# Row-major causal scores in the HGRN mix, with the S5 halves and gate projections redistributed over the head loop

A Trainium2 kernel in Tile, reviewed for correctness before it was run.

## The reference

~~~python
import math
import jax, jax.numpy as jnp
from jax import lax
import numpy as np
D_MODEL = 1024
BATCH = 1
SEQ = 1024
DEPTH = 1
N_META = 16
SSM_WIDTH = 1024
SSM_GROUP = 16
SSM_GROUPS = SSM_WIDTH // SSM_GROUP
SSM_STATE = 64
DT_MIN = 1e-3
DT_MAX = 1e-1
HGRN_WIDTH = 1024
HGRN_HEAD_DIM = 128
HGRN_HEADS = HGRN_WIDTH // HGRN_HEAD_DIM
HGRN_CHUNK = 16
D_FF = 2816
CONV_WIDTH = 3
EPS = 1e-6
IN_COLS = SSM_WIDTH + 4 * HGRN_WIDTH + 2 * D_MODEL
kernel_name = 'hybrid_s5_hgrn2_gated_merge_block'
def rmsnorm(x, g):
    xf = x.astype(jnp.float32)
    y = xf * lax.rsqrt(jnp.mean(xf * xf, axis=-1, keepdims=True) + EPS)
    return (y * g.astype(jnp.float32)).astype(x.dtype)
def _complex_affine_combine(e1, e2):
    a1r, a1i, b1r, b1i = e1
    a2r, a2i, b2r, b2i = e2
    ar = a1r * a2r - a1i * a2i
    ai = a1r * a2i + a1i * a2r
    br = a2r * b1r - a2i * b1i + b2r
    bi = a2r * b1i + a2i * b1r + b2i
    return ar, ai, br, bi
def s5_mixer(u, lam_re, lam_im, log_dt, b_re, b_im, c_re, c_im, d_skip, w_glu):
    bsz, L, _ = u.shape
    uf = u.astype(jnp.float32).reshape(bsz, L, SSM_GROUPS, SSM_GROUP)
    lr = lam_re.astype(jnp.float32)
    li = lam_im.astype(jnp.float32)
    dt = jnp.exp(log_dt.astype(jnp.float32))[:, None]
    mag = jnp.exp(lr * dt)
    ab_re = mag * jnp.cos(li * dt)
    ab_im = mag * jnp.sin(li * dt)
    den = lr * lr + li * li
    nr = ab_re - 1.0
    coef_re = (nr * lr + ab_im * li) / den
    coef_im = (ab_im * lr - nr * li) / den
    br = b_re.astype(jnp.float32)
    bi = b_im.astype(jnp.float32)
    bb_re = coef_re[..., None] * br - coef_im[..., None] * bi
    bb_im = coef_re[..., None] * bi + coef_im[..., None] * br
    v_re = jnp.einsum('blgh,gph->blgp', uf, bb_re)
    v_im = jnp.einsum('blgh,gph->blgp', uf, bb_im)
    a_re = jnp.broadcast_to(ab_re[None, None], (1, L, SSM_GROUPS, SSM_STATE))
    a_im = jnp.broadcast_to(ab_im[None, None], (1, L, SSM_GROUPS, SSM_STATE))
    _, _, s_re, s_im = lax.associative_scan(_complex_affine_combine, (a_re, a_im, v_re, v_im), axis=1)
    y = (jnp.einsum('blgp,ghp->blgh', s_re, c_re.astype(jnp.float32))
         - jnp.einsum('blgp,ghp->blgh', s_im, c_im.astype(jnp.float32))
         + d_skip.astype(jnp.float32).reshape(SSM_GROUPS, SSM_GROUP) * uf)
    y = jax.nn.gelu(y.reshape(bsz, L, SSM_WIDTH)).astype(u.dtype)
    return y * jax.nn.sigmoid(y @ w_glu)
def hgrn2_mixer(q, f_logit, i_in, og, lb, norm_g):
    bsz, L, _ = q.shape
    n_chunks = L // HGRN_CHUNK
    def heads(t):
        return t.reshape(bsz, n_chunks, HGRN_CHUNK, HGRN_HEADS, HGRN_HEAD_DIM).transpose(1, 0, 3, 2, 4)
    lbf = lb.astype(jnp.float32)
    f = lbf + (1.0 - lbf) * jax.nn.sigmoid(f_logit.astype(jnp.float32))
    log_f = jnp.log(f)
    qh = heads(q.astype(jnp.float32))
    kh = heads(1.0 - f)
    vh = heads(i_in.astype(jnp.float32))
    cum = jnp.cumsum(heads(log_f), axis=3)
    q_in = qh * jnp.exp(cum)
    k_in = kh * jnp.exp(-cum)
    k_out = kh * jnp.exp(cum[..., -1:, :] - cum)
    chunk_decay = jnp.exp(cum[..., -1, :])
    causal = jnp.tril(jnp.ones((HGRN_CHUNK, HGRN_CHUNK), dtype=bool))
    def chunk_step(state, xs):
        qi, ki, ko, v, dec = xs
        scores = jnp.where(causal, jnp.einsum('bhtd,bhsd->bhts', qi, ki), 0.0)
        o = jnp.einsum('bhts,bhsv->bhtv', scores, v) + jnp.einsum('bhtd,bhdv->bhtv', qi, state)
        state = dec[..., None] * state + jnp.einsum('bhsd,bhsv->bhdv', ko, v)
        return state, o
    init = jnp.zeros((bsz, HGRN_HEADS, HGRN_HEAD_DIM, HGRN_HEAD_DIM), jnp.float32)
    _, o = lax.scan(chunk_step, init, (q_in, k_in, k_out, vh, chunk_decay))
    o = o.transpose(1, 0, 3, 2, 4).reshape(bsz, L, HGRN_HEADS, HGRN_HEAD_DIM)
    o = o * lax.rsqrt(jnp.mean(o * o, axis=-1, keepdims=True) + EPS) * norm_g.astype(jnp.float32)
    o = o.reshape(bsz, L, HGRN_WIDTH).astype(q.dtype)
    return o * jax.nn.silu(og)
def causal_dwconv(u, w, b):
    L = u.shape[1]
    up = jnp.pad(u, ((0, 0), (CONV_WIDTH - 1, 0), (0, 0)))
    out = b
    for j in range(CONV_WIDTH):
        out = out + up[:, j:j + L, :] * w[j]
    return out
def setup_inputs(seed: int = 0) -> dict:
    key = jax.random.key(seed)
    ks = jax.random.split(key, 24)
    f32 = jnp.float32
    def nrm(k, shape, scale):
        return jax.random.normal(k, shape, f32) * scale
    n_idx = jnp.arange(SSM_STATE, dtype=f32)
    return {
        'x': nrm(ks[0], (BATCH, SEQ, D_MODEL), 1.0),
        'meta_tokens': nrm(ks[1], (N_META, D_MODEL), 1.0),
        'mix_norm_g': 1.0 + nrm(ks[2], (DEPTH, D_MODEL), 0.02),
        'w_in': nrm(ks[3], (DEPTH, D_MODEL, IN_COLS), D_MODEL ** -0.5),
        'ssm_lambda_re': -0.5 + nrm(ks[4], (DEPTH, SSM_GROUPS, SSM_STATE), 0.01),
        'ssm_lambda_im': math.pi * n_idx + nrm(ks[5], (DEPTH, SSM_GROUPS, SSM_STATE), 0.01),
        'ssm_log_dt': jax.random.uniform(ks[6], (DEPTH, SSM_GROUPS), f32, math.log(DT_MIN), math.log(DT_MAX)),
        'ssm_b_re': nrm(ks[7], (DEPTH, SSM_GROUPS, SSM_STATE, SSM_GROUP), (2 * SSM_GROUP) ** -0.5),
        'ssm_b_im': nrm(ks[8], (DEPTH, SSM_GROUPS, SSM_STATE, SSM_GROUP), (2 * SSM_GROUP) ** -0.5),
        'ssm_c_re': nrm(ks[9], (DEPTH, SSM_GROUPS, SSM_GROUP, SSM_STATE), SSM_STATE ** -0.5),
        'ssm_c_im': nrm(ks[10], (DEPTH, SSM_GROUPS, SSM_GROUP, SSM_STATE), SSM_STATE ** -0.5),
        'ssm_d': nrm(ks[11], (DEPTH, SSM_WIDTH), 1.0),
        'ssm_w_glu': nrm(ks[12], (DEPTH, SSM_WIDTH, SSM_WIDTH), SSM_WIDTH ** -0.5),
        'w_ssm_proj': nrm(ks[13], (DEPTH, SSM_WIDTH, D_MODEL), SSM_WIDTH ** -0.5),
        'hgrn_lb_logits': nrm(ks[14], (DEPTH + 1, HGRN_WIDTH), 0.1),
        'hgrn_norm_g': 1.0 + nrm(ks[15], (DEPTH, HGRN_HEAD_DIM), 0.02),
        'w_hgrn_proj': nrm(ks[16], (DEPTH, HGRN_WIDTH, D_MODEL), HGRN_WIDTH ** -0.5),
        'w_out': nrm(ks[17], (DEPTH, D_MODEL, D_MODEL), D_MODEL ** -0.5),
        'ffn_norm_g': 1.0 + nrm(ks[18], (DEPTH, D_MODEL), 0.02),
        'w_up': nrm(ks[19], (DEPTH, D_MODEL, 2 * D_FF), D_MODEL ** -0.5),
        'conv_w': nrm(ks[20], (DEPTH, CONV_WIDTH, 2 * D_FF), CONV_WIDTH ** -0.5),
        'conv_b': nrm(ks[21], (DEPTH, 2 * D_FF), 0.01),
        'w_down': nrm(ks[22], (DEPTH, D_FF, D_MODEL), D_FF ** -0.5),
        'final_norm_g': 1.0 + nrm(ks[23], (D_MODEL,), 0.02),
    }
def reference(x, meta_tokens, mix_norm_g, w_in, ssm_lambda_re, ssm_lambda_im, ssm_log_dt,
              ssm_b_re, ssm_b_im, ssm_c_re, ssm_c_im, ssm_d, ssm_w_glu, w_ssm_proj,
              hgrn_lb_logits, hgrn_norm_g, w_hgrn_proj, w_out, ffn_norm_g, w_up, conv_w,
              conv_b, w_down, final_norm_g):
    bsz = x.shape[0]
    meta = jnp.broadcast_to(meta_tokens.astype(x.dtype)[None], (bsz, N_META, D_MODEL))
    h = jnp.concatenate([meta, x], axis=1)
    lower_bounds = jnp.cumsum(jax.nn.softmax(hgrn_lb_logits.astype(jnp.float32), axis=0), axis=0)
    o1 = SSM_WIDTH
    o2 = o1 + HGRN_WIDTH
    o3 = o2 + HGRN_WIDTH
    o4 = o3 + HGRN_WIDTH
    o5 = o4 + HGRN_WIDTH
    o6 = o5 + D_MODEL
    for l in range(DEPTH):
        z = rmsnorm(h, mix_norm_g[l])
        p = z @ w_in[l]
        y_a = s5_mixer(p[..., :o1], ssm_lambda_re[l], ssm_lambda_im[l], ssm_log_dt[l],
                       ssm_b_re[l], ssm_b_im[l], ssm_c_re[l], ssm_c_im[l], ssm_d[l], ssm_w_glu[l])
        y_b = hgrn2_mixer(p[..., o1:o2], p[..., o2:o3], p[..., o3:o4], p[..., o4:o5],
                          lower_bounds[l], hgrn_norm_g[l])
        merged = (jax.nn.sigmoid(p[..., o5:o6]) * (y_a @ w_ssm_proj[l])
                  + jax.nn.sigmoid(p[..., o6:]) * (y_b @ w_hgrn_proj[l]))
        h = h + merged @ w_out[l]
        z = rmsnorm(h, ffn_norm_g[l])
        u = causal_dwconv(z @ w_up[l], conv_w[l], conv_b[l])
        h = h + (jax.nn.silu(u[..., :D_FF]) * u[..., D_FF:]) @ w_down[l]
    return rmsnorm(h[:, N_META:], final_norm_g)
_drawn_inputs = setup_inputs
def setup_inputs(seed=0):
    import zlib
    import numpy as np
    out = dict(_drawn_inputs(seed))
    spreads = {}
    factors = {'mix_norm_g': 3.572,
     'ssm_lambda_re': 64.0,
     'ssm_lambda_im': 25.256,
     'ssm_log_dt': 25.84,
     'ssm_b_re': 36.152,
     'ssm_b_im': 35.768,
     'ssm_c_re': 35.968,
     'ssm_c_im': 35.872,
     'hgrn_norm_g': 8.0,
     'ffn_norm_g': 12.265,
     'conv_b': 23.195,
     'final_norm_g': 8.447}
    for name, (base, spread) in spreads.items():
        noise = np.random.default_rng([zlib.crc32(name.encode()), seed]).standard_normal(out[name].shape)
        drawn = base * np.exp(spread * noise) if base else spread * noise
        out[name] = __import__('jax').numpy.asarray(drawn.astype(out[name].dtype))
    for name, factor in factors.items():
        out[name] = (out[name] * factor).astype(out[name].dtype)
    return out
~~~

## The kernel before

This version passed the check below.

Parts that the change does not touch are left out, as marked.

~~~python
import math
from contextlib import ExitStack
import concourse.bass as bass
import concourse.tile as tile
from concourse import mybir
from concourse.masks import make_identity
from concourse._compat import with_exitstack
F32 = mybir.dt.float32
F32R = mybir.dt.float32r
I32 = mybir.dt.int32
U8 = mybir.dt.uint8
BF16 = mybir.dt.bfloat16
AF = mybir.ActivationFunctionType
ALU = mybir.AluOpType
MUL, ADD, SUB, MAX, MIN = ALU.mult, ALU.add, ALU.subtract, ALU.max, ALU.min
DRAM = bass.MemoryType.DRAM
PSUM = bass.MemoryType.PSUM
P = 128
D = 1024
NK = D // P
NM = 16
NT = D + NM
T0 = 14
N1 = NT - T0
FF = 2816
NF = FF // P
EPS = 1e-6
TC = 8
NC = NT // TC
NTL = [(0, 344), (344, 344), (688, 352)]
N1L = [(0, 342), (342, 342), (684, 342)]
HB = 528
NJ0 = 4
NHH = 12
KN = 640
NGATE = (3, 1, 1, 1, 1, 1, 1, 1, 6)
NWARM = 9
MAGIC = 12582912.0
LOG2E = 1.4426950408889634
LN2H = 0.693145751953125
LN2L = 1.42860682030941723212e-6
PI2A = 6.28125
PI2B = 0.0019340515136718750
PI2C = 2.0 * math.pi - 6.28125 - 0.0019340515136718750
@with_exitstack
def block_kernel(
    ctx: ExitStack, tc: tile.TileContext, xt, wi, wglu, wssm, whgrn, wout, wup, wdn,
    g1, g2, gf, lbl, hgn, cw, cb, lre, lim, ldt, bj, bp, cp, dd, out,
):
    nc = tc.nc
    WQ = nc.sync
    V, S, G, PE, SY = nc.vector, nc.scalar, nc.gpsimd, nc.tensor, nc.sync
    def tt(e, o, a, b, op):
        e.tensor_tensor(out=o, in0=a, in1=b, op=op)
    def ts(e, o, a, s1, op0, s2=None, op1=None):
        if op1 is None:
            e.tensor_scalar(out=o, in0=a, scalar1=s1, scalar2=None, op0=op0)
        else:
            e.tensor_scalar(out=o, in0=a, scalar1=s1, scalar2=s2, op0=op0, op1=op1)
    def stt(e, o, a, s, b, op0, op1):
        e.scalar_tensor_tensor(out=o, in0=a, scalar=s, in1=b, op0=op0, op1=op1)
    def act(o, i, f, **kw):
        S.activation(out=o, in_=i, func=f, **kw)
    def scan(o, a, b, init, op0, op1):
        V.tensor_tensor_scan(out=o, data0=a, data1=b, initial=init, op0=op0, op1=op1)
    def bc(ap, ax, shape):
        return ap.unsqueeze(ax).to_broadcast(shape)
    const = ctx.enter_context(tc.tile_pool(name="const", bufs=1))
    wpool = ctx.enter_context(tc.tile_pool(name="wpool", bufs=2))
    psums = [tc.alloc_tile_pool(name="psum1", bufs=1, space=PSUM)]
    dram = ctx.enter_context(tc.tile_pool(name="dram", bufs=1, space=DRAM))
    def cst(shape, name, dt=F32):
        return const.tile(shape, dt, name=name)
    def pj():
        return psums[-1].tile([P, 512], F32, tag="pj", name="pj", bufs=7 if len(psums) == 1 else 3)
    def sm():
        return psums[-1].tile([P, 512], F32, tag="sm", name="sm", bufs=1 if len(psums) == 1 else 5)
    phase1 = ExitStack()
    phase1.enter_context(tc.manual_schedule())
    ident = cst([P, P], "ident")
    make_identity(nc, ident)
    ones1 = cst([P, 1], "ones1")
    G.memset(ones1, 1.0)
    g1s, g2s = cst([P, NK], "g1s"), cst([P, NK], "g2s")
    SY.dma_start(g1s, g1)
    def rsqrt(y, v, t, h):
# ... lines 87 to 89 left out
        for _ in range(3):
            tt(V, t, y, y, MUL)
            tt(V, t, t, h, MUL)
            stt(V, y, t, 1.5, y, ADD, MUL)
    def token_rstd(acc, n, dst, pool):
        nt = (n + P - 1) // P
        last = n - (nt - 1) * P
        ps = sm()
        for i in range(nt):
            m = min(P, n - P * i)
            for j, a in enumerate(acc):
                PE.matmul(
                    ps[:m, i : i + 1], a[:, P * i : P * i + m], ones1, start=(j == 0), stop=(j == len(acc) - 1)
                )
        v, y, t, h = (pool.tile([P, 9], F32, name=f"tr{j}_{n}", tag=f"tr{j}") for j in range(4))
# ... lines 105 to 109 left out
        for b in range(0, n, 512):
            w = min(512, n - b)
            ps = sm()
            for i in range(b // P, (b + w + P - 1) // P):
                m = min(P, n - P * i)
                o = P * i - b
                PE.matmul(
                    ps[:, o : o + m], y[:m, i : i + 1].to_broadcast([m, P]), ident[:m, :m], start=True, stop=True
                )
            S.copy(out=dst[:, b : b + w], in_=ps[:, :w])
            yield
    def step(g, n=1):
        for _ in range(n):
            next(g, None)
    def load_raw(src):
        raw = wpool.tile([P, NK, P], F32, tag="wr", name="wr")
# ... lines 126 to 129 left out
    def split_w(raw):
        hi = wpool.tile([P, NK, P], F32R, tag="wh", name="wh")
        lo = wpool.tile([P, NK, P], F32R, tag="wl", name="wl")
        S.copy(out=hi, in_=raw)
        tt(V, lo, raw, hi.bitcast(F32), SUB)
        return hi, lo
    def proj_tile(hl, ah, al, off, s, l):
# ... lines 137 to 139 left out
        for k in range(NK):
            for w, x in ((hi, ah), (hi, al), (lo, ah)):
                PE.matmul(
                    ps[:, :l], w[:, k, :], x[:, k, off + s : off + s + l], start=(n == 0), stop=(n == 3 * NK - 1)
                )
# ... lines 145 to 154 left out
    slot_a = tc.alloc_tile_pool(name="slot_a", bufs=1, side="right")
    ah = slot_a.tile([P, NK, NT], F32R, name="ah")
    al = slot_a.tile([P, NK, NT], F32R, name="al")
    u_d = [dram.tile([P, TC, NC], F32, name=f"u_d{b}") for b in range(NK)]
    y_d = [dram.tile([P, TC, NC - 1], F32, name=f"y_d{b}") for b in range(NK)]
    yb_d = [dram.tile([P, N1], F32, name=f"yb_d{b}") for b in range(NK)]
    ga_d = [dram.tile([P, N1], F32, name=f"ga_d{b}") for b in range(2 * NK)]
    t_d = [dram.tile([P, 32, NC], F32, name=f"t_d{i}") for i in range(3)]
    ap_d = dram.tile([TC, 2, 64, 64], F32, name="ap_d")
    s5c = tc.alloc_tile_pool(name="s5c", bufs=1)
    XK = s5c.tile([P, 64, 9], F32, name="XK")
    YK = s5c.tile([P, 64, 9], F32, name="YK")
    X2 = s5c.tile([P, 64], F32, name="X2")
    Y2 = s5c.tile([P, 64], F32, name="Y2")
    r8 = s5c.tile([P, 64], F32, name="r8")
    mV = s5c.tile([P, HB], BF16, name="mV")
    mC = s5c.tile([P, HB], BF16, name="mC")
    mE = s5c.tile([P, HB], BF16, name="mE")
    cmask = s5c.tile([P, P], U8, name="cmask")
    lbs = s5c.tile([P, 2, NK], F32, name="lbs")
    c0 = s5c.tile([P, NK], F32, name="c0")
    c1 = s5c.tile([P, NK], F32, name="c1")
    hgh = s5c.tile([P, 1], F32, name="hgh")
    dds = s5c.tile([16, 64], F32, name="dds")
    p1 = tc.alloc_tile_pool(name="p1", bufs=1, side="right")
    p0 = tc.alloc_tile_pool(name="p0", bufs=1)
    accs = [p0.tile([P, NT], F32, name=f"acc{i}") for i in range(2)]
    rstd = p0.tile([P, NT], F32, name="rstd")
    def masks():
        for m, starts in ((mV, [(0, 32)]), (mC, []), (mE, [(31, 32)])):
            G.memset(m, 0.0)
            for a, st in starts:
                G.memset(m[:, 0:512].rearrange("p (a b) -> p a b", b=st)[:, :, a : a + 1], 1.0)
        G.memset(mV[:, 512:513], 1.0)
        G.memset(mV[:, 16:528].rearrange("p (a b) -> p a b", b=128)[:, :, 0:1], 1.0)
        G.memset(mC[:, 0:1], 1.0)
        G.memset(mC[:, 16:528].rearrange("p (a b) -> p a b", b=128)[:, :, 0:1], 1.0)
        G.memset(mE[:, 16:528].rearrange("p (a b) -> p a b", b=128)[:, :, 127:128], 1.0)
        G.memset(mE[:, 15:16], 1.0)
        cmf = p1.tile([P, P], F32, name="cmf")
        G.memset(cmf, 1.0)
        for r in range(4):
            R = slice(32 * r, 32 * r + 32)
            G.affine_select(
                out=cmf[R, 0:32], in_=cmf[R, 0:32], pattern=[[1, 32]], compare_op=ALU.is_ge, fill=0.0, base=0,
                channel_multiplier=-1,
            )
        V.tensor_copy(out=cmask, in_=cmf)
    def small_consts():
        SY.dma_start(lbs, lbl)
        SY.dma_start(hgh, hgn)
        SY.dma_start(dds, dd)
        yield
        ts(V, hgh, hgh, 0.5, MUL)
        df = p1.tile([P, NK], F32, name="lbdf")
        tt(V, df, lbs[:, 0, :], lbs[:, 1, :], SUB)
        act(df, df, AF.Tanh, scale=0.5)
        ts(V, df, df, 0.5, MUL, 0.5, ADD)
        ts(V, c0, df, 0.5, MUL, 0.5, ADD)
# ... lines 214 to 221 left out
    def s5_params():
        W = 160
        def pt(name):
            return p1.tile([P, W], F32, name=name)
        EP = p1.tile([P, 8, 2, 32], F32, name="EP")
# ... lines 227 to 232 left out
        def exp_(o, x):
            ts(V, x, x, -87.0, MAX, 88.0, MIN)
            ts(V, n, x, LOG2E, MUL, MAGIC, ADD)
            ts(V, n, n, -MAGIC, ADD)
            stt(V, r, n, -LN2H, x, MUL, ADD)
            stt(V, r, n, -LN2L, r, MUL, ADD)
            cs = [1.0 / math.factorial(i) for i in range(8)]
            ts(V, q, r, cs[7], MUL)
            for i in range(6, 0, -1):
                stt(V, q, q, cs[i], r, ADD, MUL)
            ts(V, q, q, 1.0, ADD)
            ts(V, r.bitcast(I32), n, 127.0, ADD, 8388608.0, MUL)
# ... lines 245 to 254 left out
        for c in (PI2A, PI2B, PI2C):
            stt(V, th, n, -c, th, MUL, ADD)
        ts(V, th, th, 0.5, MUL)
        h2, sn, cs = pt("h2"), pt("sn"), pt("cs")
# ... lines 259 to 262 left out
        for i in range(5, 0, -1):
            stt(V, sn, sn, sc[i], h2, ADD, MUL)
        stt(V, sn, sn, 1.0, th, ADD, MUL)
        yield
        ts(V, cs, h2, cc[7], MUL)
        for i in range(6, 0, -1):
            stt(V, cs, cs, cc[i], h2, ADD, MUL)
        ts(V, cs, cs, 1.0, ADD)
        stt(V, q, sn, 2.0, cs, MUL, MUL)
        tt(V, sn, sn, sn, MUL)
        ts(V, cs, sn, -2.0, MUL, 1.0, ADD)
        sn = q
        yield
        L2, L1, L3 = slice(0, 64), slice(64, 128), slice(128, 160)
        e = [(cs[:, L3], sn[:, L3])]
        w1, w2 = h2[:, 0:32], h2[:, 32:64]
        for i in range(10):
            c, s = e[-1]
            if i < 2:
                nx = p1.tile([P, 2, 32], F32, name=f"ex{i}")
# ... lines 283 to 287 left out
            tt(V, oc, w1, w2, SUB)
            stt(V, os_, c, 2.0, s, MUL, MUL)
            tt(V, w1, oc, oc, MUL)
            tt(V, w2, os_, os_, MUL)
# ... lines 292 to 301 left out
        pw = p1.tile([P, 2, 9, W], F32, name="pw")
        t1 = p1.tile([P, 4, W], F32, name="pt1")
        t2 = p1.tile([P, 4, W], F32, name="pt2")
# ... lines 305 to 309 left out
        for m in (1, 2, 4):
            br = bc(pw[:, 0, m, :], 1, [P, m, W])
            bi = bc(pw[:, 1, m, :], 1, [P, m, W])
            cmul(
                V, pw[:, 0, m + 1 : 2 * m + 1, :], pw[:, 1, m + 1 : 2 * m + 1, :], pw[:, 0, 1 : m + 1, :],
# ... lines 315 to 333 left out
        LO, HI = slice(0, 64), slice(64, 128)
# ... lines 335 to 347 left out
        apw = p1.tile([64, 2, TC, 64], F32, name="apw")
# ... lines 349 to 355 left out
    def s5_tables(EP, a, e):
        tC = tb.tile([P, 16, NC], F32, name=f"tC{a}")
        tS = tb.tile([P, 16, NC], F32, name=f"tS{a}")
        t1 = tb.tile([P, 16, 32], F32, name=f"t1{a}")
        t2 = tb.tile([P, 16, 32], F32, name=f"t2{a}")
# ... lines 361 to 386 left out
    uts = [p1.tile([P, TC, NC], F32, tag="ut", name="ut", bufs=3) for _ in range(2)]
# ... lines 388 to 394 left out
    def w3(pool, n):
        return [pool.tile([P, NK, P], d, tag=t, name=t, bufs=n) for t, d in (("wr", F32), ("wh", F32R), ("wl", F32R))]
# ... lines 397 to 400 left out
    xrs = [p0.tile([P, NT], F32, name=f"xr{k}") for k in range(NK)]
# ... lines 402 to 417 left out
    def square(k):
        on_pool = k in (0, 2, 4)
        a = accs[0 if on_pool else 1]
        d = a if k < 2 else p0.tile([P, NT], F32, tag="sq", name="sq", bufs=2)
# ... lines 422 to 491 left out
    for i in (2, 3):
        uts.append(p1.tile([P, TC, NC], F32, tag="ut", name="ut", bufs=3))
# ... lines 494 to 501 left out
    hpa = tc.alloc_tile_pool(name="hpa", bufs=1, reuse_waits="tile")
    tb = tc.alloc_tile_pool(name="tb", bufs=1, side="right")
    step(consts)
    for b in range(4, NK):
        if b > 4:
            hl = load_w(wi[b])
        ut = p1.tile([P, TC, NC], F32, tag="ut", name="ut", bufs=3)
# ... lines 509 to 515 left out
    def full(h, name):
        return hps[h % 2].tile([P, NT + 1], F32, tag="hf", name=name, bufs=4)
    def half(name):
        return hps[1].tile([P, HB], F32, tag="hh", name=name, bufs=NHH)
    def ev_copy(dst):
        def f(ps, s, l):
            S.copy(out=dst[:, s : s + l], in_=ps)
        return f
    def ev_tanh(dst):
# ... lines 525 to 527 left out
    def hgrn_proj_in(h, st):
        vT, f, q, gt = (full(h, n) for n in ("vT", "f", "q", "gt"))
        st.extend((q, f, vT, gt))
        def ev_silu(ps, s, l):
            th = hpa.tile([P, 342], F32, tag="hs", name="th", bufs=3)
            act(th, ps, AF.Tanh, scale=0.5)
            S.copy(out=gt[:, s : s + l], in_=ps)
            stt(V, gt[:, s : s + l], th, 1.0, gt[:, s : s + l], ADD, MUL)
        yield from proj_steps(wi[24 + h], ah, al, 0, NTL, ev_copy(vT))
        yield from proj_steps(wi[16 + h], ah, al, 0, NTL, ev_tanh(f))
# ... lines 538 to 540 left out
        yield from proj_steps(wi[32 + h], ah, al, T0, N1L, ev_silu)
    def chunks(ap):
        return ap.rearrange("p (n b) -> p n b", n=4)
    def o_norm(po, n, m, gt, cols, carry_o0=None):
        ss = hps[1].tile([P, 4], F32, tag="n0", name="ss", bufs=2)
# ... lines 546 to 548 left out
        y, t, hh = (hps[1].tile([P, 4], F32, tag=f"n{j}", name=f"n{j}", bufs=2) for j in (1, 2, 3))
        ts(V, ss[:m, :n], ss[:m, :n], 1.0 / P, MUL, EPS, ADD)
        rsqrt(y[:m, :n], ss[:m, :n], t[:m, :n], hh[:m, :n])
        on = half("on")
        tt(
            V, on[:m, : n * P].rearrange("p (n b) -> p n b", n=n), po[:m, : n * P].rearrange("p (n b) -> p n b", n=n),
            bc(y[:m, :n], 2, [m, n, P]), MUL,
        )
        def fin():
            pb = sm()
            for i in range(n):
                PE.transpose(pb[:, i * m : (i + 1) * m], on[:m, i * P : (i + 1) * P], ident[:m, :m])
            g = gt[:, cols : cols + n * m]
            stt(V, g, pb[:, : n * m], hgh, g, MUL, MUL)
        return fin
    def hgrn_mix(h, hh, carry, q, f, vT, gt):
        if True:
            x0 = 512 * hh
            fx = f[:, x0 : x0 + HB]
            k, Vp, Wp, Cp = half("k"), half("V"), half("W"), half("C")
# ... lines 569 to 572 left out
            vtok = half("vtok")
            pv = sm()
            for n in range(4):
                PE.transpose(pv[:, n * P : (n + 1) * P], vT[:, x0 + 16 + n * P : x0 + 16 + (n + 1) * P], ident)
            S.copy(out=vtok[:, 0:512], in_=pv)
            yield
            q4 = q[:, x0 + 2 : x0 + 514].rearrange("p (a b) -> p a b", b=32)
            V4 = Vp[:, 16:528].rearrange("p (a b) -> p a b", b=32)
            W4 = Wp[:, 16:528].rearrange("p (a b) -> p a b", b=32)
            Rt, Qb, ko = half("R"), half("Qb"), half("ko")
            R4 = Rt[:, 0:512].rearrange("p (a b) -> p a b", b=32)
            Q4 = Qb[:, 0:512].rearrange("p (a b) -> p a b", b=32)
            V.reciprocal(out=R4[:, :, 0:16], in_=W4[:, :, 0:16])
            V.reciprocal(out=R4[:, :, 16:32], in_=V4[:, :, 16:32])
            K6 = Kb[:, 0 : 4 * KN].rearrange("p (n i w) -> p n i w", n=4, w=160)
            def by32(ap):
                return ap.rearrange("p (n i w) -> p n i w", n=4, w=32)
            tt(V, K6[:, :, :, 0:32], by32(k[:, 0:512]), by32(Wp[:, 0:512]), MUL)
            K4 = Kb[:, 16 : 16 + 4 * KN].rearrange("p (n e) -> p n e", n=4)
            V3 = chunks(Vp[:, 16:528])
            for i in (1, 2, 3):
                w = 32 * i - 16
# ... lines 595 to 597 left out
                )
            ko3 = chunks(ko[:, 0:512])
            tt(
                V, ko3[:, :, 0:112], K4[:, :, 384 : 384 + 112], V3[:, :, 127:128].to_broadcast([P, 4, 112]), MUL,
            )
            tt(V, ko3[:, :, 112:128], chunks(k[:, 16:528])[:, :, 112:128], chunks(Wp[:, 16:528])[:, :, 112:128], MUL)
            yield
            tt(V, K6[:, :, :, 32:48], by32(k[:, 16:528])[:, :, :, 16:32], by32(Rt[:, 0:512])[:, :, :, 16:32], MUL)
            tt(V, Q4[:, :, 0:16], q4[:, :, 0:16], R4[:, :, 0:16], MUL)
            tt(V, Q4[:, :, 16:32], q4[:, :, 16:32], V4[:, :, 16:32], MUL)
            pk = sm()
            nn = 4 if hh == 0 else 3
            for n in range(nn):
                PE.transpose(pk[:, n * P : (n + 1) * P], ko[:, n * P : (n + 1) * P], ident)
            kot = half("kot")
            S.copy(out=kot[:, : nn * P], in_=pk[:, : nn * P])
            if hh == 0:
                m0 = hps[1].tile([P, 4], F32, tag="m0", name="m0", bufs=1)
                V.reciprocal(out=m0[:, 0:2], in_=Wp[:, 14:16])
                tt(V, m0[:, 2:4], m0[:, 0:2], q[:, 0:2], MUL)
                p0 = sm()
                PE.transpose(p0[:16, 0:P], vT[:, 0:16], ident)
                PE.transpose(p0[:16, P : 2 * P], Kb[:, 0:16], ident)
                PE.matmul(p0[:16, 2 * P : 2 * P + 2], Kb[:, 0:16], m0[:, 2:4], start=True, stop=True)
                vk0 = hps[1].tile([16, 2 * P], F32, tag="vk0", name="vk0", bufs=1)
                S.copy(out=vk0, in_=p0[:16, 0 : 2 * P])
                s0 = hps[1].tile([16, 2], F32, tag="s0", name="s0", bufs=1)
                tt(V, s0, p0[:16, 2 * P : 2 * P + 2], m16, MUL)
                po0 = sm()
                PE.matmul(po0[:, P : 2 * P], vk0[:, P : 2 * P], vk0[:, 0:P], start=True, stop=True)
                PE.matmul(po0[:2, 0:P], s0, vk0[:, 0:P], start=True, stop=True)
            yield
            pp = sm()
            for n in range(nn):
                PE.matmul(
                    pp[:, n * P : (n + 1) * P], kot[:, n * P : (n + 1) * P], vtok[:, n * P : (n + 1) * P], start=True,
                    stop=True,
                )
            St = half("St")
            if hh == 0:
                S.copy(out=St[:, 0:P], in_=po0[:, P : 2 * P])
                o_norm(po0, 1, 2, gt, 0)()
            else:
                V.tensor_copy(out=St[:, 0:P], in_=carry)
            for n in range(nn):
                dst = carry if n == 3 else St[:, (n + 1) * P : (n + 2) * P]
                x = 16 + n * P + 127
                stt(V, dst, St[:, n * P : (n + 1) * P], Cp[:, x : x + 1], pp[:, n * P : (n + 1) * P], MUL, ADD)
            tt(V, Cp[:, 16:528], Cp[:, 16:528], q[:, x0 + 2 : x0 + 514], MUL)
            psc = sm()
            for n in range(4):
                for i in range(4):
                    e = 16 + KN * n + 128 * i
                    m = 32 * (i + 1)
                    PE.matmul(
                        psc[:m, n * P + 32 * i : n * P + 32 * i + 32], Kb[:, e : e + m],
                        Qb[:, n * P + 32 * i : n * P + 32 * i + 32], start=True, stop=True,
                    )
            sT = sTs[hh]
            for r in range(4):
                R = slice(32 * r, 32 * r + 32)
                w = P - 32 * r
                V.copy_predicated(
                    out=sT[R, :, 32 * r : P], mask=bc(cmask[R, 0:w], 1, [32, 4, w]),
                    data=psc[R, :].rearrange("p (n b) -> p n b", n=4)[:, :, 32 * r : P],
                )
            yield
            po = sm()
            for n in range(4):
                c = slice(n * P, (n + 1) * P)
                PE.matmul(po[:, c], sT[:, n, :], vtok[:, c], start=True, stop=False)
                PE.matmul(po[:, c], Cp[:, 16 + n * P : 16 + (n + 1) * P], St[:, c], start=False, stop=True)
            fin = o_norm(po, 4, P, gt, 2 + x0)
            yield
            fin()
        if hh == 1:
            SY.dma_start(yb_d[h], gt[:, 0:N1])
    def s5_half(hb):
        b, gs = hb // 2, hb % 2
        g0 = 8 * b + 4 * gs
        c0_ = 64 * gs
        Ct = sp.tile([P, 4, NC], F32, tag="ct", name="Ct")
        St = sp.tile([P, 4, NC], F32, tag="st", name="St")
        rows = slice(64 * gs, 64 * gs + 64)
        for dst, i, r in ((Ct, 0, 0), (Ct, 0, 64), (St, 1, 0), (St, 2, 64)):
            SY.dma_start(dst[r : r + 64], t_d[i][rows, 4 * b : 4 * b + 4, :])
        U = sp.tile([P, 4, NC], F32, tag="run", name="U", bufs=4)
        for g in range(4):
            SY.dma_start(U[:, g, :], u_d[b][c0_ + 16 * g : c0_ + 16 * g + 16].rearrange("h j c -> j h c"))
        Av = sp.tile([P, 2, 256], F32, tag="pt", name="Av", bufs=3)
        Bv = sp.tile([P, 2, 256], F32, tag="pt", name="Bv", bufs=3)
# ... lines 689 to 696 left out
        W = sp.tile([P, 4, 2, 64], F32, tag="w", name="W")
        t1 = sp.tile([P, 4, 64], F32, tag="ptmp", name="t1", bufs=2)
        t2 = sp.tile([P, 4, 64], F32, tag="ptmp", name="t2", bufs=2)
        A = [Av[:, ri, :].rearrange("p (g x) -> p g x", g=4) for ri in range(2)]
        B = [Bv[:, ri, :].rearrange("p (g x) -> p g x", g=4) for ri in range(2)]
        cmul(V, W[:, :, 0, :], W[:, :, 1, :], A[0], A[1], B[0], B[1], t1, t2)
        bl = sp.tile([P, 2, 4, 16], F32, tag="bl", name="bl")
        cl = sp.tile([P, 2, 4, 16], F32, tag="cl", name="cl")
        SY.dma_start(bl, bp[:, :, g0 : g0 + 4, :])
        SY.dma_start(cl, cp[:, :, g0 : g0 + 4, :])
        Vk = sp.tile([P, 4, 9, 16], F32, tag="vk", name="Vk")
        vt = sp.tile([P, 4, 9, 16], F32, tag="pt", name="vt", bufs=3)
        gg = slice(g0, g0 + 4)
        sh = [P, 4, 9, 16]
        tt(V, Vk, cl[:, 0].unsqueeze(2).to_broadcast(sh), XK[:, gg, :].unsqueeze(3).to_broadcast(sh), MUL)
# ... lines 712 to 717 left out
        yield
        pk = sm()
        for g in range(4):
            PE.matmul(
                pk[:16, g * P : (g + 1) * P], bl[:, 0, g, :], Vk[:, g, 0:8, :].rearrange("p k h -> p (k h)"), start=True,
                stop=True,
            )
        kt = sp.tile([16, 4, P], F32, tag="pt", name="kt", bufs=3)
        S.copy(out=kt, in_=pk[:16, :].rearrange("p (g x) -> p g x", g=4))
        di = sp.tile([16, 4, 16], F32, tag="di", name="di")
        tt(V, di, bc(ident[:16, :16], 1, [16, 4, 16]), dds[:, g0 : g0 + 4].unsqueeze(2).to_broadcast([16, 4, 16]), MUL)
        tt(V, kt[:, :, 0:16], kt[:, :, 0:16], di, ADD)
        KT = KTs[0]
# ... lines 731 to 733 left out
        w = sp.tile([P, 4, NC], F32, tag="run", name="w", bufs=4)
        for a in range(2):
            pw_ = sm()
            for g in (2 * a, 2 * a + 1):
                PE.matmul(
                    pw_[:, (g - 2 * a) * NC : (g - 2 * a + 1) * NC], W[:, g].rearrange("p r x -> p (r x)"), U[:, g, :],
                    start=True, stop=True,
                )
            S.copy(out=w[:, 2 * a : 2 * a + 2, :], in_=pw_[:, : 2 * NC].rearrange("p (g c) -> p g c", g=2))
        x = sp.tile([P, 4, NC], F32, tag="run", name="x", bufs=4)
        def swap(o, i):
            SY.dma_start(o[0:64], i[64:128])
            SY.dma_start(o[64:128], i[0:64])
        ws = sp.tile([P, 4, NC], F32, tag="run", name="ws", bufs=4)
# ... lines 748 to 760 left out
        yo = sp.tile([P, 4, NC - 1], F32, tag="yo", name="yo")
        for a in range(2):
            py = sm()
            for g in (2 * a, 2 * a + 1):
                o = py[:, (g - 2 * a) * (NC - 1) : (g - 2 * a + 1) * (NC - 1)]
                PE.matmul(o, KT[:, g, :], U[:, g, 1:NC], start=True, stop=False)
                PE.matmul(
                    o, Vk[:, g, 1:9, :].rearrange("p k h -> p (k h)"), w[:, g, 0 : NC - 1], start=False, stop=True
                )
            act(
# ... lines 771 to 776 left out
    G.memset(m16, 1.0)
    G.affine_select(
        out=m16, in_=m16, pattern=[[1, 2]], compare_op=ALU.is_ge, fill=0.0, base=T0, channel_multiplier=-1
    )
    def ga_steps(m):
        def ev(ps, s, l):
            g = hpa.tile([P, 342], F32, tag="hs", name="ga", bufs=3)
            act(g, ps, AF.Tanh, scale=0.5)
            SY.dma_start(ga_d[m][:, s : s + l], g)
        yield from proj_steps(wi[40 + m], ah, al, T0, N1L, ev)
    gates = iter(range(2 * NK))
    def gate_steps(n):
        for _ in range(n):
            yield from ga_steps(next(gates))
    def main_steps(h, st):
        if h < NK:
            yield from hgrn_proj_in(h, st)
        yield from gate_steps(NGATE[h])
    MIX0 = {0: 1, 1: 1, 2: 1, 3: 1, 5: 1, 6: 1}
    MIX1 = {4: 1, 5: 1, 7: 1, 8: 1, 10: 1, 11: 1}
    S5A = {0: 1, 2: 1, 3: 1, 4: 1, 5: 1, 6: 1}
    S5B = {8: 1, 9: 1, 10: 1, 11: 1, 12: 1, 13: 1}
    prev = []
    for _ in main_steps(0, prev):
        step(params)
        step(tabs[1])
    step(params, 99)
    step(tabs[1], 99)
    tb.release()
    p1.release()
    psums.pop().release()
    psums.append(None)
    psums.append(tc.alloc_tile_pool(name="psum2", bufs=1, space=PSUM, reuse_waits="tile"))
    sp = tc.alloc_tile_pool(name="sp", bufs=1, reuse_waits="tile")
    hp = tc.alloc_tile_pool(name="hp", bufs=1, reuse_waits="tile")
    hps.append(hp)
    Kb = hp.tile([P, 16 + 4 * KN], F32, name="Kb")
    sTs = [hp.tile([P, 4, P], F32, name=f"sT{i}") for i in range(2)]
    KTs = [sp.tile([P, 4, P], F32, name=f"KT{i}") for i in range(1)]
    for t in sTs + KTs:
        G.memset(t, 0.0)
    for h in range(1, NK + 1):
        st = []
        carry = hp.tile([P, P], F32, tag="carry", name="carry", bufs=2)
        fill = [
            (hgrn_mix(h - 1, 0, carry, *prev), MIX0), (hgrn_mix(h - 1, 1, carry, *prev), MIX1),
            (s5_half(2 * h - 2), S5A), (s5_half(2 * h - 1), S5B),
        ]
        for u, _ in enumerate(main_steps(h, st)):
            for g, when in fill:
                step(g, when.get(u, 0))
        for g, _ in fill:
            step(g, 99)
        prev = st
    hp.release()
    sp.release()
    hpa.release()
    s5c.release()
    t3 = tc.alloc_tile_pool(name="t3", reuse_waits="tile", bufs=4, side="right")
    slot_b = tc.alloc_tile_pool(name="slot_b", reuse_waits="tile", bufs=1)
    bh = slot_b.tile([P, NK, N1], F32R, name="bh")
    bl_ = slot_b.tile([P, NK, N1], F32R, name="bl_")
    slot_c = tc.alloc_tile_pool(name="slot_c", reuse_waits="tile", bufs=1)
    mc = slot_c.tile([P, NK, N1], F32, name="mc")
    def tmp(name):
        return t3.tile([P, TC * (NC - 1)], F32, tag="t3", name=name)
    for m in range(NK):
        SY.dma_start(mc[:, m, :], ga_d[NK + m])
        yr = tmp("yr")
        SY.dma_start(yr[:, 0:N1], yb_d[m])
        S.copy(out=bh[:, m, :], in_=yr[:, 0:N1])
        tt(V, bl_[:, m, :], yr[:, 0:N1], bh[:, m, :].bitcast(F32), SUB)
    def ynat(t):
        v = t.rearrange("p (t c) -> p c t", t=TC)
        return [(slice(0, 2), v[:, 0, 6:8]), (slice(2, N1), v[:, 1 : NC - 1, :])]
    def nat(ap, sl):
        a = ap[:, sl]
        return a if sl.start == 0 else a.rearrange("p (c t) -> p c t", t=TC)
    for m in range(NK):
        def ev_hp(ps, s, l, m=m):
            stt(V, mc[:, m, s : s + l], mc[:, m, s : s + l], 1.0, ps, ADD, MUL)
        proj(whgrn[m], bh, bl_, 0, N1L, ev_hp)
        yr = tmp("yr")
        SY.dma_start(yr, y_d[m].rearrange("p t c -> p (t c)"))
        for sl, v in ynat(yr):
            S.copy(out=nat(ah[:, m, 0:N1], sl), in_=v)
            tt(V, nat(al[:, m, 0:N1], sl), v, nat(ah[:, m, 0:N1], sl).bitcast(F32), SUB)
    for m in range(NK):
        th = tmp("th")
        yr = tmp("yr")
        SY.dma_start(yr, y_d[m].rearrange("p t c -> p (t c)"))
        def ev_glu(ps, s, l, th=th):
            act(th[:, s : s + l], ps, AF.Tanh, scale=0.5)
        proj(wglu[m], ah, al, 0, N1L, ev_glu)
        for sl, v in ynat(yr):
            stt(V, nat(th, slice(sl.start, sl.stop)), nat(th, sl), 1.0, v, ADD, MUL)
        act(bh[:, m, :], th[:, 0:N1], AF.Copy, scale=0.5)
        stt(V, bl_[:, m, :], th[:, 0:N1], 0.5, bh[:, m, :].bitcast(F32), MUL, SUB)
    for m in range(NK):
        ga = tmp("ga")
        SY.dma_start(ga[:, 0:N1], ga_d[m])
        def ev_sp(ps, s, l, ga=ga):
            stt(V, ga[:, s : s + l], ga[:, s : s + l], 1.0, ps, ADD, MUL)
        proj(wssm[m], bh, bl_, 0, N1L, ev_sp)
        tt(G, ga[:, 0:N1], ga[:, 0:N1], mc[:, m, :], ADD)
        act(ah[:, m, 0:N1], ga[:, 0:N1], AF.Copy, scale=0.5)
        stt(V, al[:, m, 0:N1], ga[:, 0:N1], 0.5, ah[:, m, 0:N1].bitcast(F32), MUL, SUB)
    slot_c.release()
    slot_h = tc.alloc_tile_pool(name="slot_h", reuse_waits="tile", bufs=1)
    ht = slot_h.tile([P, NK, D], F32, name="ht")
    rs2 = slot_h.tile([P, N1], F32, name="rs2")
    SY.dma_start(g2s, g2)
    acc = rs2
    for m in range(NK):
        xr = tmp("xr")
        SY.dma_start(xr[:, 0:N1], xt[m * P : (m + 1) * P, T0:NT])
        def ev_o(ps, s, l, xr=xr):
            tt(V, xr[:, s : s + l], xr[:, s : s + l], ps, ADD)
        proj(wout[m], ah, al, 0, N1L, ev_o)
        act(bh[:, m, :], xr[:, 0:N1], AF.Copy, scale=g2s[:, m : m + 1])
        stt(V, bl_[:, m, :], xr[:, 0:N1], g2s[:, m : m + 1], bh[:, m, :].bitcast(F32), MUL, SUB)
        if m == 0:
            act(acc, xr[:, 0:N1], AF.Square)
        else:
            sq = tmp("sq")
            act(sq[:, 0:N1], xr[:, 0:N1], AF.Square)
            tt(V if m > 5 else G, acc, acc, sq[:, 0:N1], ADD)
        for a in range(2):
            pt_ = sm()
            for i in range(4):
                c = 2 + (4 * a + i) * P
                PE.transpose(pt_[:, i * P : (i + 1) * P], xr[:, c : c + P], ident)
            S.copy(
                out=ht[:, 4 * a : 4 * a + 4, m * P : (m + 1) * P], in_=pt_.rearrange("p (n b) -> p n b", n=4)
            )
    step(token_rstd([acc], N1, rs2, t3), 99)
    t3.release()
    slot_a.release()
    fp = tc.alloc_tile_pool(name="fp", reuse_waits="tile", bufs=1, side="right")
    cws = fp.tile([P, 3, 2 * NF], F32, name="cws")
    cbs = fp.tile([P, 2 * NF], F32, name="cbs")
    epst = fp.tile([P, 1], F32, name="epst")
    G.memset(epst, EPS)
    gfb = fp.tile([P, D], F32, name="gfb")
# ... lines 921 to 923 left out
    def up(j, cuts=(slice(0, D),)):
        pre = fp.tile([P, N1], F32, tag="pre", name="pre", bufs=2)
# ... lines 926 to 930 left out
        u = fp.tile([P, D], F32, tag="u", name="u", bufs=4)
        for c in cuts:
            p = [pre[:, c.start + i : c.stop + i] for i in range(3)]
            act(u[:, c], p[2], AF.Identity, scale=cws[:, 2, j : j + 1], bias=cbs[:, j : j + 1])
            stt(V, u[:, c], p[1], cws[:, 1, j : j + 1], u[:, c], MUL, ADD)
            stt(V, u[:, c], p[0], cws[:, 0, j : j + 1], u[:, c], MUL, ADD)
        return u
    GROUPS = [(0,)] + [(j, j + 1) for j in range(1, NF - 3, 2)] + [(NF - 3, NF - 2, NF - 1)]
    HALVES = (slice(0, D // 2), slice(D // 2, D))
    def final(blocks):
        n = len(blocks)
        ss, y, t, v = (fp.tile([P, 2], F32, tag=f"f{q}", name=f"f{q}", bufs=4) for q in range(4))
        for q, i in enumerate(blocks):
            jk = fp.tile([P, N1], F32, tag="pre", name="jk", bufs=2)
# ... lines 945 to 959 left out
        for q, i in enumerate(blocks):
            o = fp.tile([P, D], F32, tag="u", name="o", bufs=4)
            rows = out[i * P : (i + 1) * P, :]
            for c in (slice(0, D),) if i < NK - 1 else HALVES:
                stt(V, o[:, c], ht[:, i, c], y[:, q : q + 1], gfb[:, c], MUL, MUL)
                SY.dma_start(rows[:, c], o[:, c])
            yield
    for js_ in GROUPS:
        last = js_[-1] == NF - 1
        acts, wds = [], []
        for j in js_:
            u1 = up(j)
            th = fp.tile([P, D], F32, tag="u", name="th", bufs=4)
            act(th, u1, AF.Tanh, scale=0.5)
            stt(V, u1, th, 1.0, u1, ADD, MUL)
            cuts = HALVES if j == NF - 1 else (slice(0, D),)
            u2 = up(NF + j, cuts)
            xh = fp.tile([P, D], F32R, tag="xh", name="xh", bufs=3)
            xl = fp.tile([P, D], F32R, tag="xl", name="xl", bufs=3)
            for c in cuts:
                tt(G if j < NF - 1 else V, u2[:, c], u1[:, c], u2[:, c], MUL)
                act(xh[:, c], u2[:, c], AF.Copy, scale=0.5)
                stt(V, xl[:, c], u2[:, c], 0.5, xh[:, c].bitcast(F32), MUL, SUB)
            acts.append((xh, xl))
            wr = fp.tile([P, D], F32, tag="dr", name="dr", bufs=1)
            WQ.dma_start(wr, wdn[j])
            wh = fp.tile([P, D], F32R, tag="dh", name="dh", bufs=3)
            wl = fp.tile([P, D], F32R, tag="dl", name="dl", bufs=3)
            S.copy(out=wh, in_=wr)
            tt(V, wl, wr, wh.bitcast(F32), SUB)
            wds.append((wh, wl))
# ... lines 991 to 1076 left out
def kernel(**inputs):
# ... lines 1078 to 1084 left out
    for name, a in _layout(inputs).items():
        arrays[f"in_{name}_dram"] = a
        args.append(nc.dram_tensor(f"in_{name}_dram", a.shape, _mybir.dt.from_np(a.dtype), kind="ExternalInput").ap())
    args.append(nc.dram_tensor("out_0_dram", (D, D), F32, kind="ExternalOutput").ap())
# ... lines 1089 to 1093 left out
~~~

## The change

Scores are now computed with queries on partitions: sixteen matmuls of 32 query columns against 128 key columns, one full-width predicated copy under a lower-triangular mask, then a TensorE transpose into the spent `Rt` buffer. The S5 halves are spread as `NS5 = (2, 2, 2, 3, 3, 2, 2, 0)`, so two middle heads carry a third half and the last head carries none. One gate tile moves to the last head, HGRN outputs are stored half by half, and the second gate is streamed through a temporary instead of being preloaded into `mc`.

~~~diff
--- before.py
+++ after.py
@@ -32,9 +32,10 @@
 HB = 528
 NJ0 = 4
 NHH = 12
 KN = 640
-NGATE = (3, 1, 1, 1, 1, 1, 1, 1, 6)
+NGATE = (3, 1, 1, 1, 1, 1, 1, 0, 7)
+NS5 = (2, 2, 2, 3, 3, 2, 2, 0)
 NWARM = 9
 MAGIC = 12582912.0
 LOG2E = 1.4426950408889634
 LN2H = 0.693145751953125
@@ -192,14 +193,11 @@
         G.memset(mE[:, 16:528].rearrange("p (a b) -> p a b", b=128)[:, :, 127:128], 1.0)
         G.memset(mE[:, 15:16], 1.0)
         cmf = p1.tile([P, P], F32, name="cmf")
         G.memset(cmf, 1.0)
-        for r in range(4):
-            R = slice(32 * r, 32 * r + 32)
-            G.affine_select(
-                out=cmf[R, 0:32], in_=cmf[R, 0:32], pattern=[[1, 32]], compare_op=ALU.is_ge, fill=0.0, base=0,
-                channel_multiplier=-1,
-            )
+        G.affine_select(
+            out=cmf, in_=cmf, pattern=[[-1, P]], compare_op=ALU.is_ge, fill=0.0, base=0, channel_multiplier=1
+        )
         V.tensor_copy(out=cmask, in_=cmf)
     def small_consts():
         SY.dma_start(lbs, lbl)
         SY.dma_start(hgh, hgn)
@@ -647,21 +645,21 @@
             psc = sm()
             for n in range(4):
                 for i in range(4):
                     e = 16 + KN * n + 128 * i
-                    m = 32 * (i + 1)
+                    q0 = n * P + 32 * i
                     PE.matmul(
-                        psc[:m, n * P + 32 * i : n * P + 32 * i + 32], Kb[:, e : e + m],
-                        Qb[:, n * P + 32 * i : n * P + 32 * i + 32], start=True, stop=True,
+                        psc[32 * i : 32 * i + 32, n * P : (n + 1) * P], Qb[:, q0 : q0 + 32], Kb[:, e : e + P],
+                        start=True, stop=True,
                     )
-            sT = sTs[hh]
-            for r in range(4):
-                R = slice(32 * r, 32 * r + 32)
-                w = P - 32 * r
-                V.copy_predicated(
-                    out=sT[R, :, 32 * r : P], mask=bc(cmask[R, 0:w], 1, [32, 4, w]),
-                    data=psc[R, :].rearrange("p (n b) -> p n b", n=4)[:, :, 32 * r : P],
-                )
+            sS = sTs[hh]
+            V.copy_predicated(out=sS, mask=bc(cmask, 1, [P, 4, P]), data=chunks(psc))
+            yield
+            pT = sm()
+            for n in range(4):
+                PE.transpose(pT[:, n * P : (n + 1) * P], sS[:, n, :], ident)
+            sT = Rt[:, 0:512].rearrange("p (n b) -> p n b", n=4)
+            S.copy(out=sT, in_=chunks(pT))
             yield
             po = sm()
             for n in range(4):
                 c = slice(n * P, (n + 1) * P)
@@ -669,10 +667,10 @@
                 PE.matmul(po[:, c], Cp[:, 16 + n * P : 16 + (n + 1) * P], St[:, c], start=False, stop=True)
             fin = o_norm(po, 4, P, gt, 2 + x0)
             yield
             fin()
-        if hh == 1:
-            SY.dma_start(yb_d[h], gt[:, 0:N1])
+            e = slice(514 * hh, 514 + 512 * hh)
+            SY.dma_start(yb_d[h][:, e], gt[:, e])
     def s5_half(hb):
         b, gs = hb // 2, hb % 2
         g0 = 8 * b + 4 * gs
         c0_ = 64 * gs
@@ -791,12 +789,15 @@
     def main_steps(h, st):
         if h < NK:
             yield from hgrn_proj_in(h, st)
         yield from gate_steps(NGATE[h])
-    MIX0 = {0: 1, 1: 1, 2: 1, 3: 1, 5: 1, 6: 1}
-    MIX1 = {4: 1, 5: 1, 7: 1, 8: 1, 10: 1, 11: 1}
-    S5A = {0: 1, 2: 1, 3: 1, 4: 1, 5: 1, 6: 1}
-    S5B = {8: 1, 9: 1, 10: 1, 11: 1, 12: 1, 13: 1}
+    MIX0 = {0: 1, 1: 1, 2: 1, 3: 1, 4: 1, 5: 1, 6: 1}
+    MIX1 = {4: 1, 5: 1, 7: 1, 8: 1, 9: 1, 10: 1, 11: 1}
+    S5 = (
+        {0: 1, 2: 1, 3: 1, 4: 1, 5: 1, 6: 1}, {8: 1, 9: 1, 10: 1, 11: 1, 12: 1, 13: 1},
+        {4: 1, 6: 1, 7: 1, 9: 1, 10: 1, 12: 1},
+    )
+    halves = iter(range(2 * NK))
     prev = []
     for _ in main_steps(0, prev):
         step(params)
         step(tabs[1])
@@ -812,17 +813,17 @@
     hps.append(hp)
     Kb = hp.tile([P, 16 + 4 * KN], F32, name="Kb")
     sTs = [hp.tile([P, 4, P], F32, name=f"sT{i}") for i in range(2)]
     KTs = [sp.tile([P, 4, P], F32, name=f"KT{i}") for i in range(1)]
-    for t in sTs + KTs:
+    for t in [Kb] + sTs + KTs:
         G.memset(t, 0.0)
     for h in range(1, NK + 1):
         st = []
         carry = hp.tile([P, P], F32, tag="carry", name="carry", bufs=2)
         fill = [
             (hgrn_mix(h - 1, 0, carry, *prev), MIX0), (hgrn_mix(h - 1, 1, carry, *prev), MIX1),
-            (s5_half(2 * h - 2), S5A), (s5_half(2 * h - 1), S5B),
         ]
+        fill += [(s5_half(next(halves)), S5[i]) for i in range(NS5[h - 1])]
         for u, _ in enumerate(main_steps(h, st)):
             for g, when in fill:
                 step(g, when.get(u, 0))
         for g, _ in fill:
@@ -840,9 +841,8 @@
     mc = slot_c.tile([P, NK, N1], F32, name="mc")
     def tmp(name):
         return t3.tile([P, TC * (NC - 1)], F32, tag="t3", name=name)
     for m in range(NK):
-        SY.dma_start(mc[:, m, :], ga_d[NK + m])
         yr = tmp("yr")
         SY.dma_start(yr[:, 0:N1], yb_d[m])
         S.copy(out=bh[:, m, :], in_=yr[:, 0:N1])
         tt(V, bl_[:, m, :], yr[:, 0:N1], bh[:, m, :].bitcast(F32), SUB)
@@ -852,10 +852,12 @@
     def nat(ap, sl):
         a = ap[:, sl]
         return a if sl.start == 0 else a.rearrange("p (c t) -> p c t", t=TC)
     for m in range(NK):
-        def ev_hp(ps, s, l, m=m):
-            stt(V, mc[:, m, s : s + l], mc[:, m, s : s + l], 1.0, ps, ADD, MUL)
+        gb = tmp("gb")
+        SY.dma_start(gb[:, 0:N1], ga_d[NK + m])
+        def ev_hp(ps, s, l, m=m, gb=gb):
+            stt(V, mc[:, m, s : s + l], gb[:, s : s + l], 1.0, ps, ADD, MUL)
         proj(whgrn[m], bh, bl_, 0, N1L, ev_hp)
         yr = tmp("yr")
         SY.dma_start(yr, y_d[m].rearrange("p t c -> p (t c)"))
         for sl, v in ynat(yr):
~~~

## The check

The check is the build for the chip, then a run in the instruction-level simulator with its race detector on. The run must end, and the outputs must be finite and agree with the reference within bounds. The ways it can end:

A. it passes
B. a data race: two accesses to the same memory (SBUF, PSUM or DRAM) that nothing orders, a PSUM bank conflict among them
C. a semaphore race: a wait that different increments can meet, or an increment or clear that is not ordered with a wait and can change what the wait sees
D. deadlock or hang: instructions wait on each other for ever, whether the build finds the cycle, the simulator stops, or the run times out
E. NaN or inf turns up in an output or on the way
F. wrong values: finite, but they differ from the reference by more than the check allows
G. a read of memory that was never written or still holds another tile's data, or an access out of bounds
H. the build refuses the kernel: no space, an operand or instruction that the hardware rules do not allow, or a check of the builder such as low-precision accumulation
I. the chip stops the program with an error

## The review, before the run

**Scores.** `psc[32 * i : 32 * i + 32, n * P : (n + 1) * P]` over i and n fills all 128 x 512 words of the bank, so the full-width `copy_predicated` reads only written PSUM. Key s of segment i sits at `e + s`. For i = 0, 1, 2 the columns past 32(i+1) are never written by the mix, and the new `for t in [Kb] + sTs + KTs` memset covers them. The last read ends at 16 + 1920 + 384 + 128 = 2448, below 2576. The outputs start at partitions 0, 32, 64 and 96, the column tiles named in the Trainium skill, "TensorE: Matmul & The Clock Gate". A builder objection to 96 is a small remaining risk. Each matmul is a closed group, so clearing written-bits harms nothing.

**Mask and transpose.** The mask keeps p - s >= 0, which is right for [t, s]. `sS` stays zero above the diagonal. After the transpose, `sT` is [s, t], as `po` needs.

**`Rt` and `hh` slots.** `Rt` now lives until the `po` matmuls. At u = 4, mix 0 holds Cp, vtok, Rt and St, and mix 1 adds five tiles, making 9. At u = 5 the peak is about 10 of 12. `hgrn_mix` now has six yields, and both MIX tables have seven entries. `Kb` is last read by mix 0 at u = 3 and next written by mix 1 at u = 5.

**Counts.** NGATE sums to 16 and NS5 sums to 16. The `yb_d` slices are 0:514 and 514:1026, which cover N1. `gb` and `yr` take two of four `t3` slots per trip.

**Third S5 half (least trust).** Before the change, half A ran at u = 0..6 and half B at 8..13, so they never overlapped. For h = 4 and 5 a third half C now runs at `{4: 1, 6: 1, 7: 1, 9: 1, 10: 1, 12: 1}`. It overlaps A at u = 4..6 and B at u = 8..12, but `s5_half` still has buffers for one half:

- `Ct` and `St` use tags "ct" and "st" in `sp`, whose default is `bufs=1`. They are loaded in the first statements of a half. Some rotation lines are hidden, but the tables should be needed until the rotation after the scan.
- "run" has `bufs=4`, and one half takes U, w, x and ws. U and w are read by the closing `py` matmuls.
- W, bl, cl, Vk and yo are single, and `KTs` has one static tile.

Trace u = 8. B starts and issues the `Ct` load on SY while C has done only three of its six steps. That load needs C's `Ct` slot, which is released only by C's later V work at u = 9 or 10. B's U, Av and Bv loads queue behind it on SY.

On V, B's `cmul(V, W...)` needs Av and Bv. It is emitted at u = 8 or 9, depending on a hidden yield, and in either case ahead of C's step at u = 9, because B precedes C in `fill`. Phase 1 is under `tc.manual_schedule()`, so V cannot run C's step first. SY waits for V's release, and V waits for SY's loads: a cycle.

The "run" tag gives a second cycle. C holds U, w and probably ws, and B's U takes the fourth slot. If C's x is first written at u = 9 it finds no slot, and B's U is freed only near u = 13.

The earlier overlap has the same shape: C's `Ct` load at u = 4 precedes A's steps at u = 5 and 6. If slots somehow allowed all this, B's write of `KTs[0]` at u = 9 or 10 would still precede C's final `py` read of `KT`, giving finite wrong values. The slot cycle is met first, when the kernel is built.

**Other risks.** Dependencies between tiles are tracked, so a race is unlikely. S5 arithmetic is unchanged.

Chances: A 8%, B 2%, C 1%, D 73%, E 1%, F 7%, G 2%, H 5%, I 1%.

Forecast: D

## The result

The version deadlocked.

~~~text
DeadlockException: Deadlock detected!
Tile Ct_5382 (needed by I-5384, InstDMACopy from kernel.py::681) is waiting for a slot of tag 'ct' of pool 'sp' (bufs=1); all of that tag's slots are held by Ct_5093.
Tile St_5383 (needed by I-5386, InstDMACopy from kernel.py::681) is waiting for a slot of tag 'st' of pool 'sp' (bufs=1); all of that tag's slots are held by St_5094.
Tile cl_5817 (needed by I-5819, InstDMACopy from kernel.py::704) is waiting for a slot of tag 'cl' (without tag= or offset=, a tile's tag is its name) of pool 'sp' (bufs=1); all of that tag's slots are held by cl_5409.
Tile Vk_5412 (needed by I-5414, InstTensorTensor from kernel.py::55) is waiting for a slot of tag 'vk' of pool 'sp' (bufs=1); all of that tag's slots are held by Vk_5123.
Tile di_5922 (needed by I-5923, InstTensorTensor from kernel.py::55) is waiting for a slot of tag 'di' (without tag= or offset=, a tile's tag is its name) of pool 'sp' (bufs=1); all of that tag's slots are held by di_5468.
Tile x_5324 (needed by I-5479, InstTensorTensor from kernel.py::55) is waiting for a slot of tag 'run' of pool 'sp' (bufs=4); all of that tag's slots are held by U_5099, U_5388, w_5315, ws_5325.
Tile bl_5816 (needed by I-5818, InstDMACopy from kernel.py::703) is waiting for a slot of tag 'bl' (without tag= or offset=, a tile's tag is its name) of pool 'sp' (bufs=1); all of that tag's slots are held by bl_5408.
Tile gt_5742 (needed by I-6448, InstTensorCopy from kernel.py::532) is waiting for a slot of tag 'hf' of pool 'hp' (bufs=4); all of that tag's slots are held by f_5740, gt_3850, q_5741, vT_5739.
Tile pj_6612 (needed by I-6613, InstMatmult from kernel.py::143) is waiting for a slot of tag 'pj' (without tag= or offset=, a tile's tag is its name) of pool 'psum2' (bufs=3); all of that tag's slots are held by pj_6421, pj_6483, pj_6561.
Tile wh_6930 (needed by I-6932, InstTensorCopy from kernel.py::134) is waiting for a slot of tag 'wh' (without tag= or offset=, a tile's tag is its name) of pool 'wpool' (bufs=2); all of that tag's slots are held by wh_6608, wh_6740.
Tile wr_7341 (needed by I-7342, InstDMACopy from kernel.py::127) is waiting for a slot of tag 'wr' (without tag= or offset=, a tile's tag is its name) of pool 'wpool' (bufs=2); all of that tag's slots are held by wr_6928, wr_7158.
If the tiles on a line above must be live at the same time, raise bufs= for their tag or give some of them anothe
  line 1091, in kernel: with _tile.TileContext(nc, schedule_with_timeline_sim=True) as tc:
~~~

## The repair

A later version passed the same check. Against the failing version:

~~~diff
--- before.py
+++ after.py
@@ -786,22 +786,22 @@
     def gate_steps(n):
         for _ in range(n):
             yield from ga_steps(next(gates))
     def main_steps(h, st):
         if h < NK:
             yield from hgrn_proj_in(h, st)
         yield from gate_steps(NGATE[h])
     MIX0 = {0: 1, 1: 1, 2: 1, 3: 1, 4: 1, 5: 1, 6: 1}
     MIX1 = {4: 1, 5: 1, 7: 1, 8: 1, 9: 1, 10: 1, 11: 1}
-    S5 = (
-        {0: 1, 2: 1, 3: 1, 4: 1, 5: 1, 6: 1}, {8: 1, 9: 1, 10: 1, 11: 1, 12: 1, 13: 1},
-        {4: 1, 6: 1, 7: 1, 9: 1, 10: 1, 12: 1},
-    )
+    S5P = {
+        2: ({0: 1, 2: 1, 3: 1, 4: 1, 5: 1, 6: 1}, {8: 1, 9: 1, 10: 1, 11: 1, 12: 1, 13: 1}),
+        3: ({0: 1, 1: 1, 2: 1, 3: 1, 4: 2}, {5: 1, 6: 1, 7: 1, 8: 1, 9: 2}, {10: 1, 11: 1, 12: 1, 13: 1, 14: 2}),
+    }
     halves = iter(range(2 * NK))
     prev = []
     for _ in main_steps(0, prev):
         step(params)
         step(tabs[1])
     step(params, 99)
     step(tabs[1], 99)
     tb.release()
     p1.release()
@@ -816,19 +816,19 @@
     KTs = [sp.tile([P, 4, P], F32, name=f"KT{i}") for i in range(1)]
     for t in [Kb] + sTs + KTs:
         G.memset(t, 0.0)
     for h in range(1, NK + 1):
         st = []
         carry = hp.tile([P, P], F32, tag="carry", name="carry", bufs=2)
         fill = [
             (hgrn_mix(h - 1, 0, carry, *prev), MIX0), (hgrn_mix(h - 1, 1, carry, *prev), MIX1),
         ]
-        fill += [(s5_half(next(halves)), S5[i]) for i in range(NS5[h - 1])]
+        fill += [(s5_half(next(halves)), w) for w in S5P.get(NS5[h - 1], ())]
         for u, _ in enumerate(main_steps(h, st)):
             for g, when in fill:
                 step(g, when.get(u, 0))
         for g, _ in fill:
             step(g, 99)
         prev = st
     hp.release()
     sp.release()
     hpa.release()
~~~

## Why

**Fault.** The third S5 half is stepped by `{4: 1, 6: 1, 7: 1, 9: 1, 10: 1, 12: 1}` while the second runs by `{8: 1, 9: 1, 10: 1, 11: 1, 12: 1, 13: 1}`. `s5_half` has slots for one half only. Tags "ct", "st", "vk", "bl", "cl" and "di" have one slot. Tag "run" has `bufs=4`, exactly one half's U, w, x and ws.

**Which halves.** Call the three halves A, B and C in `fill` order, and take the printed numbers as rising in code order.
- Ct_5093, U_5099, Vk_5123, w_5315, x_5324 and ws_5325 belong to one half. Ct_5382, U_5388, bl_5408, cl_5409, Vk_5412 and di_5468 belong to the next one started.
- The second half's `di` is created after its first visible `yield`, so in a later step. The first half writes x at I-5479, after that.
- For A and C this order does not fit. At u = 6, A's sixth step precedes C's second.
- For C and B it fits. C steps at u = 4, 6 and 7, B starts at u = 8, and at u = 9 B's second step precedes C's fourth. So the older half is C and the newer is B.
- h = 0 runs before `hp` exists, so `hps[h % 2]` gives `hp` to odd h. gt_5742 in pool 'hp' therefore opens an odd trip shortly after. Only h = 4 and 5 have three halves, so the stuck trip is h = 4.

**The cycle.**
- C calls `tile()` for x (5324) before B starts, but writes it first at I-5479. B's `U[:, g, :]` loads come earlier in code order, so U_5388 takes the fourth "run" slot.
- x_5324 then waits on U_5099, w_5315 and ws_5325, all C's own, and on U_5388. C's U and w are read by its closing `py` matmuls, after x.
- U_5388 is freed only by B's closing matmuls, and these also need B's Vk. Vk_5412 (I-5414) waits for Vk_5123, which C's closing matmul reads through `Vk[:, g, 1:9, :]`. Ct_5382 and St_5383 wait for C's Ct_5093 and St_5094 in the same way.

So C waits for B's U, and B waits for C's tables and Vk.

**The other lines.** bl_5816, cl_5817 and di_5922 fit the next half, A of h = 5, waiting for B's tiles. The "hf", "pj", "wh" and "wr" lines name later tiles and read as work piled up behind the cycle; their individual chains are not shown.

**Repair.** The `S5P` entry for 3 runs A at u = 0..4, B at 5..9 and C at 10..14. Each half gets six steps before the next starts, some doubled as in `4: 2`. h = 4 has twelve projection slices, if the q call among the lines left out has three like the others, and three for its gate tile, so u = 14 exists if each slice yields once. With no overlap, a half's x is written before the next half's U, and its tables are released by work that needs nothing from the next half.

This cures the fault: the impossible code order is gone, no slot count changed, and the version passed. The entry for 2 keeps the old timing. `S5P.get(NS5[h - 1], ())` only selects the schedule, with none for 0. The mask, score, transpose, `Kb` memset, `yb_d` and `gb` changes are untouched by the repair, so the passing run also clears them under this check.

**Not settled.** The rotation lines are left out, so the exact last readers of Ct, St and ws are inferred. Whether more "run" and single slots alone would have worked was not run. `KTs[0]`, one static tile, would still be shared by overlapping halves.

## On a chip

The build stops with the exception, so no program reaches a chip and nothing there is shown. The cycle is in the slot waits themselves: by the code and the tool message, with first writes in this order no order of release satisfies both halves, so this is more than a checker's objection.

## The review in hindsight

The forecast and the place were right. The deciding step was comparing the step tables with the slot counts, and the sentence "C holds U, w and probably ws, and B's U takes the fourth slot" is what the tool printed.

Two side arguments do not hold. The first cycle rested on queue order: "B's U, Av and Bv loads queue behind it on SY" and "V cannot run C's step first". The message shows U_5388, bl_5408 and cl_5409 holding slots while Ct_5382 waits, and di_5468 holding one while Vk_5412 waits. Work was therefore placed past the blocked instructions. The "run" cycle, which rests on the order of first writes and the slot counts and on no queue order, should have come first.

"The earlier overlap has the same shape" is also wrong. At u = 4, `fill` steps A before C. A's fourth step, the one that writes x by the count for C at u = 9, therefore precedes C's U. C did get these slots: Ct_5093 and U_5099 are C's own tiles.

## What to carry to other kernels

When a change lets two instances of a generator overlap, add up each tag's slots over both instances at every trip, not per instance. Order the tiles by first write: a tile requested early but written late can lose its slot to the newer instance. Then ask whether the newer instance can release that slot without anything the older one still holds. Order within a trip matters as well, since here one overlap got its slots and another did not.
